# A change to a kernel

A Trainium2 kernel in raw Bass. Each change is traced through the code before it is run; then its result is given, and at the end why.

## The inputs

From the reference program:

~~~python
D_MODEL = 1024
BATCH = 1
SEQ = 512
DEPTH = 2
GRID_W = 64
CTX_LEN = 256
D_MIX = D_MODEL
D_FOURIER = D_MIX // 2
FOURIER_GROUPS = 8
FOURIER_GW = D_FOURIER // FOURIER_GROUPS
D_MLSTM = D_MIX - D_FOURIER
MLSTM_HEADS = 4
MLSTM_HD = D_MLSTM // MLSTM_HEADS
N_GATE = 4 * MLSTM_HEADS
D_IN = D_FOURIER + 2 * D_MLSTM + N_GATE
CONV_K = 3
CHUNK = 128
D_FF = 2816
N_MOD = 9
FFN_RES = 0.5
EPS = 1e-6
kernel_name = "hybrid_fourier_mlstm_macaron_dit"
_drawn_inputs = setup_inputs
def setup_inputs(seed: int = 0) -> dict:
    key = jax.random.key(seed)
    ks = jax.random.split(key, 20)
    nrm = lambda k, shape, s: jax.random.normal(k, shape, jnp.float32) * s
    forget_bias = jnp.linspace(3.0, 6.0, MLSTM_HEADS, dtype=jnp.float32)
    gb = nrm(ks[14], (DEPTH, 4, MLSTM_HEADS), 0.1)
    gb = gb + jnp.stack([jnp.zeros_like(forget_bias), forget_bias,
                         jnp.zeros_like(forget_bias), forget_bias])[None]
    return {
        "x": nrm(ks[0], (BATCH, SEQ, D_MODEL), 1.0),
        "c": nrm(ks[1], (BATCH, D_MODEL), 1.0),
        "ctx": nrm(ks[2], (BATCH, CTX_LEN, D_MODEL), 1.0),
        "c_ctx": nrm(ks[3], (D_MODEL,), 1.0),
        "w_ada": nrm(ks[4], (DEPTH, D_MODEL, N_MOD * D_MODEL), 0.5 * D_MODEL ** -0.5),
        "b_ada": nrm(ks[5], (DEPTH, N_MOD * D_MODEL), 0.02),
        "norm_w": 1.0 + nrm(ks[6], (DEPTH, 6, D_MODEL), 0.05),
        "w_ff_in": nrm(ks[7], (DEPTH, 2, D_MODEL, 2 * D_FF), D_MODEL ** -0.5),
        "w_ff_out": nrm(ks[8], (DEPTH, 2, D_FF, D_MODEL), D_FF ** -0.5),
        "w_in": nrm(ks[9], (DEPTH, D_MODEL, D_IN), D_MODEL ** -0.5),
        "w_fmix": nrm(ks[10], (DEPTH, FOURIER_GROUPS, FOURIER_GW, FOURIER_GW), FOURIER_GW ** -0.5),
        "conv_w": nrm(ks[11], (DEPTH, CONV_K, CONV_K, D_MLSTM), (CONV_K * CONV_K) ** -0.5),
        "conv_b": nrm(ks[12], (DEPTH, D_MLSTM), 0.02),
        "w_qkv": nrm(ks[13], (DEPTH, 3, MLSTM_HEADS, MLSTM_HD, MLSTM_HD), MLSTM_HD ** -0.5),
        "gate_b": gb,
        "mlstm_norm_w": 1.0 + nrm(ks[15], (DEPTH, D_MLSTM), 0.05),
        "w_out": nrm(ks[16], (DEPTH, D_MIX, D_MODEL), D_MIX ** -0.5),
    }
def setup_inputs(seed=0):
    import zlib
    import numpy as np
    out = dict(_drawn_inputs(seed))
    spreads = {}
    factors = {'conv_b': 3.072, 'mlstm_norm_w': 4.469}
    for name, (base, spread) in spreads.items():
        noise = np.random.default_rng([zlib.crc32(name.encode()), seed]).standard_normal(out[name].shape)
        drawn = base * np.exp(spread * noise) if base else spread * noise
        out[name] = __import__('jax').numpy.asarray(drawn.astype(out[name].dtype))
    for name, factor in factors.items():
        out[name] = (out[name] * factor).astype(out[name].dtype)
    return out
~~~

## The kernel

This version passes the check below. Parts that the changes do not touch are left out, as marked.

~~~python
from contextlib import ExitStack, contextmanager
import numpy as np
import concourse.bass as bass
from concourse import mybir
F32 = mybir.dt.float32
F32R = mybir.dt.float32r
BF16 = mybir.dt.bfloat16
ALU = mybir.AluOpType
ACT = mybir.ActivationFunctionType
AX_X = mybir.AxisListType.X
P = 128
D = 1024
KC = D // P
# ... lines 14 to 16 left out
DEPTH = 2
D_FF = 2816
FC = D_FF // P
HEADS, HD = 4, 128
GW = 384
GT = GW // P
SLOT = 2048
HB = 512
# ... lines 25 to 29 left out
HG = FC * GW
A_H = XN
# ... lines 32 to 43 left out
HALVES = 9 * D // HB
# ... lines 45 to 121 left out
def build(nc, x_in, w_ada0, w_ada_t, c_row_in, w_ff_in, w_ff_out, w_in, w_gates, w_out, w_qkv, cvec_in, gate_b_in,
          b_col_in, nw_col_in, nw_out_in, convw_in, convb_in, hn_w_in, fmix_in, dft_l_in, dft_c_in, dft_g_in, tri_in, x_out, gate_out_rows, nm_store, out):
    ctx = ExitStack()
    with ctx:
        def sb(name, shape, dt=F32):
            return ctx.enter_context(nc.sbuf_tensor(name, shape, dt))
# ... lines 128 to 130 left out
        x = sb("x", [P, NT, D])
# ... lines 132 to 147 left out
        acc = sb("acc", [P, 2, HB])
        junk = sb("junk", [P, D], BF16)
        silu_row = sb("silu_row", [P, 2, D])
        ada_col = sb("ada_col", [P, 4, 2])
        gate_row = sb("gate_row", [P, 2, D])
        ident = sb("ident", [P, P])
        mask = sb("mask", [P, 2, P], BF16)
        ident_bf = sb("ident_bf", [P, P], BF16)
        ones = sb("ones", [P, 8])
        cvec = sb("cvec", [P, KC, 2])
        silu_c = sb("silu_c", [P, KC, 2])
        b_col = sb("b_col", [P, DEPTH * HALVES * 4])
# ... lines 160 to 162 left out
        m_scale, m_shift = silu_c, cvec
# ... lines 164 to 168 left out
        eps = ones[:, 1:2]
        ps = ctx.enter_context(nc.psum_tensor("ps", [P, 8, 512], F32))
        def at(off, n):
            return arena[:, off:off + n]
        hid = at(A_H, 2 * HG).rearrange("p (g c w) -> p g c w", g=2, c=FC)
        hid_w = at(A_H, FC * SEQ).rearrange("p (c w) -> p c w", c=FC)
        dummy = at(A_DUMMY, D)
        def hidden(sub, g, c):
            w = sub["groups"][g] * P
            src = hid_w if sub["final"] else hid[:, g]
# ... lines 179 to 198 left out
        def pair_at(par0, i):
            off = (0, 2 * HB, 0, 2 * HB)[i]
            n = HB if i == 3 else 2 * HB
            return [w_all[:, par0 if i < 2 else 1 - par0, a, off:off + n] for a in range(2)]
        def pair_raw(par0, i, r, first):
            if i == 1:
                return s_sum(par0, first)
            return r[:, (0, None, HB, 3 * HB)[i]:(2 * HB, None, 3 * HB, 4 * HB)[i]]
        def s_sum(par0, first):
            if first:
                return at(A_H + 2 * HG // 2 - 2 * HB - 256, 2 * HB).rearrange("p (a n) -> p a n", a=2)
            return w_sum[:, 1 - par0, :, 3 * HB:4 * HB]
# ... lines 211 to 215 left out
        def fast_out(sub, g, f):
            if sub["final"]:
                dst = hid_w[:, f:f + 1, g * sub["wide"]:(g + 1) * sub["wide"]]
            else:
                dst = hid[:, g, f:f + 1, :]
# ... lines 221 to 223 left out
        def scale_unit(k):
            if k == KC - 1:
                return acc[:].rearrange("p a n -> p (a n)")
            return at(A_H + (4 * GW, A_DUMMY - A_H + D, HG, HG + D, HG + 2 * D, HG + 3 * D, HG + KC * HB + 3 * D)[k], D)
        def shift_unit(k):
            if k < 2 * GT:
# ... lines 230 to 235 stand in the diff
        def ys(i):
            return at(A_YS + i * D, D) if i < 3 else at(A_H + HG + KC * HB + (i - 3) * D, D)
        def in_parts(sub, groups):
            if not sub["final"]:
                return [(2 * g, 0, g * GW, GW) for g in groups]
# ... lines 241 to 243 left out
        def gate_out(sub, f, part):
# ... lines 245 to 247 left out
            else:
                src = hid[:, b // 2, bass.ds(f, 1), 0:wd] if not isinstance(f, int) else hid[:, b // 2, f:f + 1, 0:wd]
            return src.rearrange("p a w -> p (a w)")
        mixT = hid
# ... lines 252 to 297 left out
        den = head(8 * NT).rearrange("p (a d t) -> p a d t", a=4, d=2)
        inter_bank, intra_bank, max_bank = (2, 6), (4, 0), (2, 6)
        def hsum(h):
            return convT[:, h, :].rearrange("p (t n) -> p t n", t=NT)
# ... lines 302 to 308 stand in the diff
            "xs_out x_back t_f t_x t_hi t_lo s_add s_sum q_hi q_lo prod snap c11 c12 c22 silu11 "
            "y_sq y_done std1 x_new std2 rs2 xs xT modded xn_hi xn_done "
            "gated gate_in dft_in out_dma dve act_ms act_ms2 "
            "lead_mm lead_sb win_evac mix_const g_cp g_tok g_abs g_exp g_ln g_lf g_b g_r g_rT g_rmx g_rr g_m g_dec g_bc g_rows g_T g_arg g_w nm_hi nm_lo nm_st nm_in nm_sel "
# ... lines 313 to 318 left out
        S["x_first"] = [ctx.enter_context(nc.semaphore(f"s_x_first{i}")) for i in range(GT)]
# ... lines 320 to 348 left out
        def psum_tile(i):
            return ps[:, 2 * i:2 * i + 2, :].rearrange("p b n -> p (b n)")
# ... lines 351 to 374 left out
        def mixer_act(act, sub, split_w, first_out, late_split, load_constants):
# ... lines 376 to 379 left out
            def evac(ch):
                n = n0 + ch // 2 + (1 if ch >= 4 else 0)
                act.wait_ge(S["w_used"], 2 * n + ch % 2 + 1 + START)
                if ch < 4:
                    ins = nc.scalar.activation(xmT[:, ch, GW:TOK], ps[:, ch, 0:GW], ACT.Copy)
                for g in range(2 if ch >= 4 else 0):
                    w, b = sub["groups"][g] * P, ch % 3
                    src = ps[:, b + 3 * g, 0:w] if ctx_out else ps[:, b, g * w:g * w + w]
                    ins = nc.scalar.activation(mixT[:, g, ch - 4, 0:w], src, ACT.Sigmoid if ch >= 8 else ACT.Copy)
                ins.then_inc(S["win_evac"], 1)
            def conv_silu(h):
                act.wait_ge(S["conv"], 4 * m + h + 1)
                nc.scalar.activation(convT[:, h, :], convT[:, h, :], ACT.Silu).then_inc(S["conv_silu"], 1)
            def split(s):
                split_w(n0 + s, (n0 + s) % 2, KC * 16 if s == 2 else SLOT)
            def lead_out(ch, turned):
                act.wait_ge(S["lead_mm"], 4 * m + ch + 1)
                act.wait_ge(S["xT"], sub["xn"] - GT + turned)
                nc.scalar.activation(xmT[:, ch, 0:GW], ps[:, ch, 0:GW], ACT.Copy).then_inc(S["lead_sb"], 1)
# ... lines 399 to 415 left out
            nc.scalar.activation(g_abs, g_abs, ACT.Exp, scale=-1.0).then_inc(S["g_exp"], 1)
            act.wait_ge(S["g_exp"], m + 1)
            nc.scalar.activation(g_abs, g_abs, ACT.Ln, bias=ones[:, 0:1]).then_inc(S["g_ln"], 1)
# ... lines 419 to 443 left out
            def take(dst, src, scale, signal):
                nc.scalar.activation(dst, src, ACT.Copy, scale=scale).then_inc(S[signal], 1)
# ... lines 446 to 458 left out
            def weights(h, d):
# ... lines 460 to 463 left out
                for t in outs[0] + outs[1]:
                    col = scan_col(d, scan_k(d, t), h)
                    ins = nc.scalar.activation(wt[:, d, t, :], ps[:, max_bank[d] + t // GT, (t % GT) * P:(t % GT + 1) * P], ACT.Exp,
                                               bias=r_tok[:, col:col + 1])
                ins.then_inc(S["wt_sb"], 1)
            def deviation(h):
                act.wait_ge(S["hvar"], 4 * m + h + 1)
                nc.scalar.activation(den[:, 0, 0, 0:n_out], mv[:, 0:n_out, 1], ACT.Sqrt, bias=eps[:, 0:1]).then_inc(S["hstd"], 1)
# ... lines 472 to 501 left out
        def mixer_dve(dve, own, sub, split_w, first_out):
# ... lines 503 to 608 left out
            def values(h, d):
                if d == 0:
                    dve.wait_ge(S["qkv_sb"], 4 * (4 * m + h) + 4)
                nc.vector.tensor_tensor(wv[:, d], vtok, wst[:, d, :, h].unsqueeze(2).to_broadcast([P, NT, HV]), ALU.mult).then_inc(S["wv_sb"], 1)
# ... lines 613 to 634 left out
            def gather(h, d):
                md = 2 * (4 * m + h) + d
                parts = [(g, len(outs[g]), num[:, d, g * GT:g * GT + len(outs[g]), :]) for g in range(2)]
# ... lines 638 to 687 left out
            nc.vector.tensor_tensor(nm_pick, ident[0:16, 0:8], ident[0:16, 8:16], ALU.add).then_inc(S["nm_sel"], 1)
# ... lines 689 to 717 left out
        def mixer_pe(pe, sub, turn_late, banks_free):
            mm = nc.tensor.matmul
# ... lines 720 to 769 left out
            mm(ps[0:1, 7, 160:224], ones[:, 0:1], lfs.rearrange("p d k h -> p (d k h)"), start=True, stop=True).then_inc(S["g_b"], 1)
            chunk(6, out_groups)
            pe.wait_ge(S["g_r"], m + 1)
            nc.tensor.transpose(ps[0:64, 7, 224:352], r_tok, ident[:]).then_inc(S["g_rT"], 1)
            chunk(7, out_groups)
            pe.wait_ge(S["g_rmx"], m + 1)
            mm(ps[0:1, 7, 352:416], cols[0:64, 2:3], ident[0:64, 0:64], start=True, stop=True).then_inc(S["g_rr"], 1)
# ... lines 777 to 780 left out
            mm(ps[:, 7, 420:484], ones[0:1, 0:1].to_broadcast([1, P]), dec0, start=True, stop=True).then_inc(S["g_bc"], 1)
# ... lines 782 to 840 left out
            def inter(h, d):
# ... lines 842 to 844 left out
                for t in outs[0] + outs[1]:
                    g, i = t // GT, t % GT
                    ins = mm(ps[:, inter_bank[d] + g, i * HV:(i + 1) * HV], qT[:, t * P:(t + 1) * P], cst[:, d, scan_k(d, t), :],
                             start=True, stop=True)
                ins.then_inc(S["inter_mm"], 1)
            def intra(h, d):
# ... lines 851 to 854 left out
                for t in outs[0] + outs[1]:
                    g, i = t // GT, t % GT
                    ins = mm(ps[:, intra_bank[d] + g, i * HV:(i + 1) * HV], wt[:, d, t, :], vtok[:, t, :], start=True, stop=True)
                ins.then_inc(S["io_mm"], 1)
            def fold_weights(h):
# ... lines 860 to 862 left out
                mm(ps[:, 6, 0:P], dft_g[:, 0:P], fmix_w[:, h, :], start=True, stop=True)
                mm(ps[:, 6, P:2 * P], dft_g[:, P:2 * P], fmix_w[:, h, :], start=True, stop=True).then_inc(S["ab_mm"], 1)
            def dft(h):
# ... lines 866 to 870 left out
                for t in range(NTL):
                    odd = t // 2
                    ins = mm(ps[:, 7, odd * CTX:(odd + 1) * CTX], xab[:, t, :], dft_l[:, t, :], start=(t % 2 == 0), stop=(t % 2 == 1))
                if ctx_out:
                    for t in range(2):
                        ins = mm(ps[:, 6, 0:CTX], xab[:, NTL + t, :], dft_c[:, t, :], start=(t == 0), stop=(t == 1))
                ins.then_inc(S["f_mm"], 1)
            gt = sub["groups"][0]
            def transform(h):
# ... lines 880 to 883 left out
                for b, t0, nt in ((6, 0, NTL), (7, NTL, NT - NTL))[:2 if ctx_out else 1]:
                    for i in range(nt):
                        mm(ps[:, b, i * P:(i + 1) * P], tile(t0 + i), ab[:, i % 2 * P:(i % 2 + 1) * P], start=True, stop=True)
                    ins = mm(ps[0:1, b, P:2 * P], tile(t0 + 1)[:, 0:1], ab[:, 0:P], start=True, stop=True)
# ... lines 888 to 914 left out
        def _(sp):
            loop = plain_loop(sp)
            def load(n, par, src, width=SLOT, split=None):
                if not isinstance(n, int) or n >= 2:
                    sp.wait_ge(S["w_lo"], n - 1 + START)
                dst = raw[par][:, 0:width] if split is None else raw[par][:].rearrange("p (c n) -> p c n", c=split)
                sp.dma_start(dst, src).then_inc(S[f"w_raw{par}"], 16)
            def unit(count, half, u):
                l, h = divmod(half, HALVES)
                sp.wait_ge(S["ada_used"], 2 * count + START)
                src = w_ada_t[l].rearrange("(h u) p k -> u p h k", u=4)[u, :, h, :]
                sp.dma_start(acc[:].rearrange("p a n -> p (a n)"), src).then_inc(S["ada_raw"], 16)
            def shift(k):
                sp.dma_start(shift_unit(k), w_ada0[k]).then_inc(S["shift_raw"][k], 16)
            def scale(k):
                sp.dma_start(scale_unit(k), w_ada_t[0, KC + k]).then_inc(S["scale_raw"][k], 16)
            def load_x(tiles, name):
                for t in tiles:
                    sp.dma_start(x[:, t, :], x_in[t]).then_inc(S[name], 16)
            def maxima_rows(sub):
                m = sub["mix"]
                sp.wait_ge(S["nm_hi"], m + 1)
                sp.wait_ge(S["nm_lo"], m + 1)
                sp.dma_start(nm_store.rearrange("a r n -> r a n"), hj_all[0:64, :, 0, 0:P].bitcast(F32)).then_inc(S["nm_st"], 16)
                sp.wait_ge(S["nm_st"], 16 * (m + 1))
                sp.wait_ge(S["w_used"], 2 * (sub["slot"] + 7) + START)
                for a in range(2):
                    rows = nm_store[a].rearrange("(d k h) n -> d h k n", d=2, h=HEADS)
                    for d, k0, k1, t0 in ((0, 2, 6, 0), (0, 0, 2, 4), (1, 0, 6, 0)):
                        src = rows[d, :, k0:k1, :] if d == 0 else rows[d, :, k1 - 1::-1, :]
                        p0 = 8 * a + 4 * d
                        dst = xn_lo[p0:p0 + 4, KC - 1, t0 * P:(t0 + k1 - k0) * P].bitcast(F32).rearrange("p (k n) -> p k n", n=P)
# ... lines 947 to 967 stand in the diff
                sp.dma_start(dst, src).then_inc(S["consts"], 16)
            for sub in SUBS:
                l, j, n0 = sub["l"], sub["j"], sub["slot"]
                par0 = n0 % 2
                if sub["kind"] == "ffn":
# ... lines 973 to 978 left out
                    for k in ahead:
                        if k + 1 in ahead:
                            load(n0 + k + 1, (par0 + k + 1) % 2, w_ff_in[l, j // 2, k + 1 - LEAD])
                        if k == LEAD and sub["fast"] and sub["st"]:
                            sp.wait_ge(S["xs"], sub["xn"])
                            for t in range(NT):
                                sp.dma_start(x_out[t], x[:, t, :]).then_inc(S["xs_out"], 16)
# ... lines 986 to 990 left out
                else:
                    src = w_in[l].rearrange("(k p) n -> p k n", p=P)
                    for s in range(7):
                        if s == 2:
                            load(n0 + 2, par0, w_gates[l], KC * 16)
                        else:
                            c0 = (D // 2, 3 * D // 4, 0, 0, D // 4, D, 5 * D // 4)[s]
                            load(n0 + s, (par0 + s) % 2, src[:, :, c0:c0 + 256], split=KC)
                    w = w_out[l].rearrange("(s c p) n -> s p c n", c=2, p=P)
                for g in range(len(sub["groups"])):
                    pb = (n0 + sub["in_slots"] + g * sub["k_slots"]) % 2
                    held = None
                    for s, n, par, what, st in out_steps(sub, g, loop, 0):
                        if sub["kind"] == "mix" or g or not isinstance(s, int) or s:
                            load(n, (pb + par) % 2, w[s], split=2)
                        if sub["fast"] and g == 0 and isinstance(s, int) and s == 1:
                            sp.wait_ge(S["prod"], 6 * ST * (sub["st"] + 1) - 1)
                            if sub["st"]:
                                sp.wait_ge(S["xs_out"], 16 * NT * sub["st"])
                            for t in range(NT):
                                sp.dma_start(x[:, t, :], (x_out if sub["st"] else x_in)[t]).then_inc(S["x_back"], 16)
# ... lines 1012 to 1016 left out
            for p_ in range(NTL):
                sp.wait_ge(S["x_new"], SUBS[-1]["y"] + p_ + 1)
                sp.dma_start(out[p_], x[:, p_, :]).then_inc(S["out_dma"], 16)
            sp.wait_ge(S["out_dma"], 16 * NTL)
        @block.gpsimd
        def _(pool):
            nc.gpsimd.memset(ones[:, 0:1], 1.0)
            nc.gpsimd.memset(eps, EPS)
            nc.gpsimd.memset(ident[:], 0.0).then_inc(S["pool_consts"], 1)
            pool.wait_ge(S["pool_consts"], 1)
            nc.gpsimd.affine_select(out=ident[:], in_=ident[:], compare_op=ALU.not_equal, fill=1.0, base=0,
                                    pattern=[[-1, P]], channel_multiplier=1).then_inc(S["pool_consts"], 1)
            steps = Count(pool, S["fold"])
            def fold(sub, h):
# ... lines 1031 to 1044 left out
                nc.gpsimd.tensor_tensor(t_[0], up, down2, ALU.add)
                nc.gpsimd.tensor_tensor(t_[1], down, up2, ALU.add)
                nc.gpsimd.tensor_tensor(t_[2], up, down2, ALU.subtract)
                nc.gpsimd.tensor_tensor(t_[3], down, up2, ALU.subtract)
                for i in range(2):
                    ins = nc.gpsimd.tensor_tensor(spare[i], at_tok(i * q, 1), at_tok(n + i * q, 1), ALU.add)
# ... lines 1051 to 1054 left out
                for i0, a, b, op in ((0, 0, 1, ALU.add), (n, 0, 1, ALU.subtract), (q, 2, 3, ALU.subtract), (n + q, 2, 3, ALU.add)):
# ... lines 1056 to 1060 left out
                if sum(sub["groups"]) == NT:
# ... lines 1062 to 1064 left out
                    steps.mark(nc.gpsimd.tensor_tensor(c2, cx[:, 1:P], cx[:, CTX - 1:P:-1], ALU.add))
# ... lines 1066 to 1073 left out
            def rebuild(sub):
                pool.wait_ge(S["xn_done"], sub["xn"])
                for kh in range(2):
                    hi, lo = x_block(sub, kh, 0)
                    nc.gpsimd.tensor_tensor(t_raw(sub, kh), hi.bitcast(F32), lo.bitcast(F32), ALU.add).then_inc(S["t_x"], 1)
# ... lines 1079 to 1096 left out
            for t in range(GT):
                pool.wait_ge(S["x_first"][t], 16)
# ... lines 1099 to 1112 left out
        def _(act):
            loop = plain_loop(act)
            def split_w(n, par, width=SLOT):
# ... lines 1116 to 1120 left out
                nc.scalar.activation(w_hi[par][:, 0:width], raw[par][:, 0:width], ACT.Copy).then_inc(S["w_hi"], 1)
            def hj(sub, g, c, hs, b):
# ... lines 1123 to 1131 left out
                nc.scalar.activation(split_h(sub, b)[0][:, 0:w], hidden(sub, g, c), ACT.Copy).then_inc(S["hj_hi"], 1)
# ... lines 1133 to 1149 left out
            def prenorm_stat(xi, t, i):
                nc.scalar.activation(dummy, x[:, t, :], ACT.Square, scale=1.0 / 32,
                                     accum_out=stat[:, i, 3:4]).then_inc(S["act_ms2"], 1)
                act.wait_ge(S["act_ms2"], xi + 1)
                nc.scalar.activation(stat[:, i, 4:5], stat[:, i, 3:4], ACT.Sqrt, bias=eps[:, 0:1]).then_inc(S["std2"], 1)
            def prenorm_scale(xi, t, i):
                act.wait_ge(S["rs2"], xi + 1)
                nc.scalar.activation(ys(i), x[:, t, :], ACT.Copy, scale=stat[:, i, 5:6]).then_inc(S["xs"], 1)
            def prenorm_split(xi, t, b):
                act.wait_ge(S["modded"], xi + 1)
                nc.scalar.activation(xn_hi[:, :, t * P:(t + 1) * P], ps[:, b:b + 2, :].rearrange("p b (c w) -> p (b c) w", w=P),
                                     ACT.Copy).then_inc(S["xn_hi"], 1)
            def mean_square(yi, i, src):
                nc.scalar.activation(dummy, src, ACT.Square, scale=1.0 / 32, accum_out=stat[:, i, 0:1]).then_inc(S["y_sq"], 1)
                act.wait_ge(S["y_sq"], yi + 1)
                nc.scalar.activation(stat[:, i, 1:2], stat[:, i, 0:1], ACT.Sqrt, bias=eps[:, 0:1]).then_inc(S["std1"], 1)
# ... lines 1166 to 1168 left out
            def square_y(sub, g, i):
# ... lines 1170 to 1174 left out
                mean_square(sub["y"] + g * sub["groups"][0] + i, i, psum_tile(i))
# ... lines 1176 to 1202 left out
            def gate_store(sub, b):
# ... lines 1204 to 1209 left out
                nc.scalar.activation(rows, ps[0:2 * KC, b, 0:P], ACT.Copy).then_inc(S["gate_sb"], 1)
                act.wait_ge(S["gate_sb"], sub["gate"] + 1)
                act.dma_start(gate_out_rows, rows).then_inc(S["gate_st"], 16)
            def gate_load(sub):
                act.wait_ge(S["gate_st"], 16 * (sub["gate"] + 1))
                src = gate_out_rows.rearrange("(k s) p -> s k p", s=2)
                for s in range(2):
                    act.dma_start(gate_row[:, s, :].rearrange("q (k p) -> q k p", p=P), src[s:s + 1].to_broadcast([P, KC, P])).then_inc(S["gate_in"], 16)
            def first_out(sub):
# ... lines 1219 to 1233 stand in the diff
                nc.scalar.activation(xT_first[:, :, t * P:(t + 1) * P], ps[:, b:b + 2, :].rearrange("p b (c w) -> p (b c) w", w=P),
                                     ACT.Copy).then_inc(S["xT_sb"], 1)
# ... lines 1236 to 1242 stand in the diff
            prenorm_scale(0, 0, 0)
            first_stat(2)
            prenorm_scale(1, 1, 1)
            prenorm_scale(2, 2, 2)
# ... lines 1247 to 1254 stand in the diff
                part = xT_first[:, k, :]
                nc.scalar.activation(part, part, ACT.Identity, scale=scale_col[:, k, 0:1], bias=m_shift[:, k, 0:1]).then_inc(S["first_act"], 1)
                act.wait_ge(S["first_act"], k + 1)
                nc.scalar.activation(xn_hi[:, k, 0:GW], part, ACT.Copy).then_inc(S["first_hi"], 1)
                if k == 2:
                    split_w(1, 1)
            def gate_silu(sub, k, n, f, s, groups):
                act.wait_ge(S["w_used"], n * 2 + 2 + START)
                for part in in_parts(sub, groups):
                    b, col, _, wd = part
                    ins = nc.scalar.activation(gate_out(sub, f, part), ps[:, s * 4 + b, col:col + wd], ACT.Silu)
# ... lines 1266 to 1299 left out
            def late_turned(sub, i):
# ... lines 1301 to 1303 left out
                for k in range(KC):
                    part = ps[:, b + k // 4, (k % 4) * P:(k % 4 + 1) * P]
                    s = 0 if i == 0 else 1
                    ins = nc.scalar.activation(part, part, ACT.Identity, scale=m_scale[:, k, s:s + 1], bias=m_shift[:, k, s:s + 1])
# ... lines 1308 to 1331 left out
            def t_hi(sub, i, a):
                act.wait_ge(S["t_f"], 6 * sub["st"] + a)
                nc.scalar.activation(t_block(sub, i)[0], t_raw(sub, {1: 0, 3: 2, 2: 3, 4: 1}[i]), ACT.Copy).then_inc(S["t_hi"], 1)
            def pair_hi(sub, i, r, first=False):
                par0 = sub["slot"] % 2
                ins = nc.scalar.activation(pair_out(par0, i, 0), pair_raw(par0, i, raw[r], first), ACT.Copy)
                ins.then_inc(S["w_hi" if i == 3 else "q_hi"], 1)
            def copy_out(sub, i, bank_):
                nc.scalar.activation(fast_tmp(sub, i), ps[:, bank_, 0:sub["wide"]], ACT.Copy).then_inc(S["snap"], 1)
            def fast_in(sub):
# ... lines 1342 to 1365 left out
                for q, s in fast_steps(sub, loop, 0):
# ... lines 1367 to 1387 left out
                    nc.scalar.activation(fast_tmp(sub, 2 * s), fast_tmp(sub, 2 * s), ACT.Silu).then_inc(S["silu11"], 1)
# ... lines 1389 to 1395 left out
                    nc.scalar.activation(fast_tmp(sub, 2 * s + 1), fast_tmp(sub, 2 * s + 1), ACT.Silu).then_inc(S["silu"], 1)
# ... lines 1397 to 1400 left out
            for sub in SUBS:
# ... lines 1402 to 1415 left out
                for g in range(len(sub["groups"])):
# ... lines 1417 to 1426 left out
                    done = 0
                    for s, n, par, what, st in out_steps(sub, g, loop, 0):
# ... lines 1429 to 1445 left out
                        if st is not None:
                            stage(sub, 0, st)
                            done = st + 1
# ... lines 1449 to 1456 left out
        def _(dve):
# ... lines 1458 to 1474 left out
            def unit(count, half, u):
# ... lines 1476 to 1479 left out
                for s in range(n_streams):
                    dve.wait_ge(S["ada_used"], count * 2 + (s + START))
                    ins = nc.vector.scalar_tensor_tensor(out=junk[:], in0=acc[:].rearrange("p a n -> p (a n)"), scalar=1.0,
                                                         in1=silu_row[:, s, :], op0=ALU.mult, op1=ALU.mult,
# ... lines 1484 to 1487 left out
            def add_bias(h, hl, src):
                bias = b_col[:, bass.ds(h * 4, 4)].unsqueeze(2).to_broadcast([P, 4, 2])
                dst = vecs[:, bass.ds(hl, 1), :, :].rearrange("p a c s -> p (a c) s")
                nc.vector.tensor_tensor(dst, src, bias, ALU.add).then_inc(S["fin_read"], 1)
# ... lines 1492 to 1494 left out
            def gate_cols(sub):
                h = 6 * sub["j"] + 4
                dve.wait_ge(S["fin_read"], sub["l"] * HALVES + h + 2)
                nw = nw_out[:, sub["l"], sub["j"], :].rearrange("p (a c) -> p a c", a=2).unsqueeze(3).to_broadcast([P, 2, 4, 2])
# ... lines 1499 to 1501 left out
            def make_mod(l, j):
                h = 6 * j
                dve.wait_ge(S["fin_read"], l * HALVES + h + 4)
                nc.vector.tensor_copy(m_shift[:], vecs[:, h:h + 2].rearrange("p a c s -> p (a c) s"))
                own.link(nc.vector.scalar_tensor_tensor(
                    out=m_scale[:], in0=vecs[:, h + 2:h + 4].rearrange("p a c s -> p (a c) s"), scalar=1.0,
                    in1=nw_col[:, l, j, :].unsqueeze(2).to_broadcast([P, KC, 2]), op0=ALU.add, op1=ALU.mult))
# ... lines 1509 to 1511 left out
            def prenorm_mod(xi, t, b):
# ... lines 1513 to 1515 left out
                own.link(nc.vector.tensor_tensor(tile, tile, m_scale[:, :, s].unsqueeze(2).to_broadcast([P, KC, P]), ALU.mult))
                nc.vector.tensor_tensor(tile, tile, m_shift[:, :, s].unsqueeze(2).to_broadcast([P, KC, P]),
                                        ALU.add).then_inc(S["modded"], 1)
# ... lines 1519 to 1523 left out
            def residual(sub, g, i):
                dve.wait_ge(S["y_sq"], sub["y"] + g * sub["groups"][0] + i + 1)
                t = tiles_of(sub)[g][i]
                nc.vector.tensor_tensor(ys(i), psum_tile(i), gate_row[:, 0 if t < NTL else 1, :], ALU.mult).then_inc(S["gated"], 1)
# ... lines 1528 to 1530 left out
                nc.vector.scalar_tensor_tensor(out=x[:, t, :], in0=ys(i), scalar=stat[:, i, 2:3], in1=x[:, t, :],
                                               op0=ALU.mult, op1=ALU.add).then_inc(S["x_new"], 1)
# ... lines 1533 to 1568 left out
                    dve.wait_ge(S["x_back"], 16 * NT * (sub["st"] + 1))
                dve.wait_ge(S["gate_in"], 32 * (sub["gate"] + 1))
                for i in range(sub["groups"][g]):
                    residual(sub, g, i)
            def first_out(sub):
# ... lines 1574 to 1607 stand in the diff
            dve.wait_ge(S["first_lo"], KC)
            for name in ("modded", "xn_hi", "xn_done"):
                dve.sem_inc(S[name], GT)
            def gate_mul(sub, k, f, s, groups):
                dve.wait_ge(S["silu"], k + (sub["proj"] + 1))
# ... lines 1613 to 1617 left out
            def lead(prev, sub):
# ... lines 1619 to 1643 left out
                mod_(2)
                split_w(n0 + 3, 1 - par0)
                lo_(2)
                gate_mul(sub, 2, 2, 0, (0,))
                split_w(n0 + 4, par0)
# ... lines 1649 to 1660 stand in the diff
                for k in range(3, 5):
                    scale_part(k, 1)
                prenorm_rs(GT + 2, GT + 2)
                for k in range(5, KC):
                    scale_part(k, 1)
                dve.wait_ge(S["ada0_used"], 2 * KC)
                own.link(nc.vector.tensor_tensor(scale_col[:, :, 1], scale_sum[:, :, 1], scale_bias, ALU.add))
# ... lines 1668 to 1680 left out
                nc.vector.tensor_copy(ident_bf[:], ident[:])
                nc.vector.tensor_scalar(mask[:], tri, -1.0, -NEG, ALU.add, ALU.mult).then_inc(S["dve_consts"], 1)
# ... lines 1683 to 1699 left out
            def fast_in(sub):
# ... lines 1701 to 1703 left out
                for i in range(2):
                    hi, lo = x_block(sub, i, 1)
                    t_add(sub, i + 1, 2 + i, hi.bitcast(F32), lo.bitcast(F32), ALU.add)
# ... lines 1707 to 1730 left out
                for q in range(ST):
# ... lines 1732 to 1740 left out
                    nc.vector.tensor_tensor(g_h, g_h, ps[:, d, 0:w], ALU.add).then_inc(S["c11"], 1)
# ... lines 1742 to 1747 left out
                    nc.vector.tensor_tensor(p5, p5, ps[:, a, 0:w], ALU.add).then_inc(S["c22"], 1)
# ... lines 1749 to 1753 left out
                    nc.vector.tensor_tensor(u_h, u_h, ps[:, b, 0:w], ALU.add).then_inc(S["c12"], 1)
# ... lines 1755 to 1769 left out
            for sub in SUBS:
# ... lines 1771 to 1786 left out
                for g in range(len(sub["groups"])):
# ... lines 1788 to 1797 left out
                    done = 0
                    for s, n, par, what, st in out_steps(sub, g, own.loop, 0):
# ... lines 1800 to 1809 left out
                        if st is not None:
                            stage(sub, 0, st)
                            done = st + 1
                if sub["final"]:
                    evacuate(sub, 0)
                for s in range(done, norm_stages(sub, 0)):
# ... lines 1816 to 1820 left out
        def _(pe):
            loop = plain_loop(pe)
            mm = nc.tensor.matmul
            pe.sem_inc(S["w_used"], START)
            def project_in(sub, n, par, b, groups=(0, 1)):
# ... lines 1826 to 1828 left out
                for c in range(2):
                    for k in range(KC):
                        for i, (w, xx) in enumerate(((hi, xn_hi), (hi, xn_lo), (lo, xn_hi))):
                            for part, col, t0, wd in in_parts(sub, groups):
                                ins = mm(ps[:, 4 * b + part + c, col:col + wd], w[:, k, c, :], xx[:, k, t0:t0 + wd],
                                         start=(k == 0 and i == 0), stop=(k == KC - 1 and i == 2))
                ins.then_inc(S["w_used"], 2)
            def product(par0, block_, xx, bank_, start):
                i = 2 * (block_ // 2)
                hi, lo = (w[:, (block_ - i) * HB:(block_ - i + 1) * HB] for w in pair_at(par0, block_ // 2))
                for k in range(4):
                    c = slice(k * P, (k + 1) * P)
                    for a, (w, x_) in enumerate(((hi, xx[0]), (hi, xx[1]), (lo, xx[0]))):
                        ins = mm(ps[:, bank_, 0:xx[0].shape[-1]], w[:, c], x_[:, k, :], start=start and k == 0 and a == 0,
# ... lines 1843 to 1867 left out
            def project_out(sub, g, s, n, par, q0, first, last):
# ... lines 1869 to 1872 left out
                def part(i, c):
                    for a, (xx, w) in enumerate(((halves[c][0], hi), (halves[c][0], lo), (halves[c][1], hi))):
                        for hf in range(2):
                            ins = mm(ps[:, 2 * i + hf, :], xx[:, i * P:(i + 1) * P], w[:, c, hf * 512:(hf + 1) * 512],
# ... lines 1877 to 1897 left out
            def gate_rows(sub, b):
# ... lines 1899 to 1902 left out
                nc.tensor.transpose(ps[0:2 * KC, b, 0:P], vecs[:, h:h + 2].rearrange("p a c s -> p (a c s)"), ident[:]).then_inc(S["row_mm"], 1)
            def turn(xi, i, rows, b=6, before=0):
                pe.wait_ge(S["xs"], xi + 1)
                if xi > before:
                    pe.wait_ge(S["xn_done"], xi - before)
                if rows:
                    pe.wait_ge(S["gate_sb"], rows)
                for c in range(KC):
# ... lines 1911 to 1931 stand in the diff
                pe.wait_ge(S["first_lo"], k + 1)
                if k == 0:
                    pe.wait_ge(S["w_lo"], n + 1 + START)
                for c in range(2):
                    for i, (w, xx) in enumerate(((hi, xn_hi), (hi, xn_lo), (lo, xn_hi))):
                        ins = mm(ps[:, 4 * n + c, 0:GW], w[:, k, c, :], xx[:, k, 0:GW], start=(k == 0 and i == 0), stop=(k == KC - 1 and i == 2),
# ... lines 1938 to 1959 stand in the diff
                     turn_bank((sub["l"], sub["j"]), i), min(i, 1))
            def banks_free(sub, k):
                if sub["y"]:
                    pe.wait_ge(S["gated"], sub["y"] - sub["late"] + min(k, sub["late"]))
# ... lines 1964 to 1991 left out
            for sub in SUBS:
# ... lines 1993 to 2012 left out
                for g in range(len(sub["groups"])):
# ... lines 2014 to 2016 left out
                    done = 0
                    for s, n, par, what, st in out_steps(sub, g, loop, 0):
# ... lines 2019 to 2028 left out
                        if st is not None and not sub["final"]:
# ... lines 2030 to 2032 left out
                            done = st + 1
                for s in range(done, norm_stages(sub, 0)):
# ... lines 2035 to 2037 left out
def kernel(x, c, ctx, c_ctx, w_ada, b_ada, norm_w, w_ff_in, w_ff_out, w_in, w_fmix, conv_w, conv_b, w_qkv, gate_b,
# ... lines 2039 to 2059 left out
    group = D // 2 // 8
# ... lines 2061 to 2105 left out
~~~

## The check

Each version is built for the chip and then run in the instruction-level simulator with its race detector on. The run must end, and the outputs must be finite and agree with the reference within bounds. A version can fail by a data race, a semaphore race, a deadlock, NaN or inf, wrong values, a read of memory that it has not written, or a refusal by the build. The simulator fills memory that was never written with NaN and refuses most reads of bytes that still belong to an earlier tile. The race detector takes semaphore waits and drains, with what follows from them, as order. Queue order serves between TensorE's matmuls and transposes, except in the row-tile case below; on another engine it does not order a compute instruction's write after an earlier compute instruction's read, whatever the distance. It also counts as data races, when nothing orders them, two engines on one PSUM bank and 32-partition quadrant, reads included; two matmuls from different row tiles of one tiling mode into one bank and quadrant; and two Pool instructions in which different Q7 cores both read or both write the same 16 partitions, the cores being counted from each operand's start partition. A wait on an engine's compute instruction covers its earlier compute instructions. Most reads of SBUF or PSUM bytes last written under another tensor's name are refused, padding included.

## Change 1, to the kernel above

~~~diff
--- before.py
+++ after.py
@@ -230,6 +230,7 @@
                 block = at(k // GT * KC * TOK, KC * TOK).rearrange("p (k t) -> p k t", k=KC)
                 return block[:, :, GW + k % GT * P:GW + (k % GT + 1) * P]
             return gate_row[:, k - 2 * GT, :].rearrange("p (k n) -> p k n", k=KC)
+        shift_sb = hid[0:2, 0, 0:3, :].rearrange("p c w -> p (c w)")[:, 0:2 * HB].rearrange("p (a n) -> p a n", a=2)
         scale_col = vecs[:, 16:18].rearrange("p a c s -> p (a c) s")
         scale_sum = vecs[:, 2:4].rearrange("p a c s -> p (a c) s")
         scale_bias = vecs[:, 14, :, :].rearrange("p c s -> p (c s)")
@@ -302,7 +303,7 @@
         S = {}
         for name in (
             "c_in silu_one row_spread x_late mod_made mod_act early_consts consts pool_consts ada0_used dve_consts "
-            "shift_mm shift_read scale_one xT_sb first_mod first_act first_hi first_lo "
+            "c_late shift_mm shift_read shift_sb shift_cols scale_one xT_sb first_mod first_act first_hi first_lo "
             "w_raw0 w_raw1 w_hi w_lo w_used "
             "ada_raw ada_used c_row silu_row fin_read gate_cols row_mm gate_sb gate_st silu_c "
             "silu h_done hj_hi hj_lo "
@@ -947,21 +948,24 @@
                         sp.dma_start(dst, src).then_inc(S["nm_in"], 16)
             sp.dma_start(cvec[:], cvec_in).then_inc(S["c_in"], 16)
             shift(0)
+            sp.dma_start(x[:, 0, :], x_in[0]).then_inc(S["x_first"][0], 16)
             shift(1)
-            for t in range(GT):
+            for t in range(1, GT):
                 sp.dma_start(x[:, t, :], x_in[t]).then_inc(S["x_first"][t], 16)
             for dst, src in ((b_col[:], b_col_in), (nw_col[:], nw_col_in)):
                 sp.dma_start(dst, src).then_inc(S["early_consts"], 16)
+            shift(2)
+            shift(3)
             scale(0)
             load(0, 0, w_ff_in[0, 0, 0])
-            shift(2)
             scale(1)
-            shift(3)
+            sp.dma_start(silu_row[:, 1, :], c_row_in[:, 1, :].to_broadcast([P, D])).then_inc(S["c_late"], 16)
             scale(2)
+            for k in range(4, KC):
+                shift(k)
+            scale(3)
             load(1, 1, w_ff_in[0, 0, 1])
-            for k in range(3, KC):
-                if k + 1 < KC:
-                    shift(k + 1)
+            for k in range(4, KC):
                 scale(k)
             load_x(range(GT, NT), "x_late")
             for dst, src in ((nw_out[:], nw_out_in), (convw[:], convw_in), (convb[:], convb_in), (hn_w[:], hn_w_in), (tri, tri_in), (gate_b[:], gate_b_in)):
@@ -1219,15 +1223,11 @@
                 nb = sub["slot"] + sub["in_slots"]
                 for c in range(2):
                     hj(sub, 0, c, 2 * nb + c, nb % 2 * 2 + c)
-            act.dma_start(silu_row[0:1], c_row_in).then_inc(S["c_row"], 16)
+            act.dma_start(silu_row[0:1, 0], c_row_in[:, 0]).then_inc(S["c_row"], 16)
             act.wait_ge(S["c_in"], 16)
             nc.scalar.activation(silu_c[:], cvec[:], ACT.Silu).then_inc(S["silu_c"], 1)
             act.wait_ge(S["c_row"], 16)
-            for s in range(2):
-                nc.scalar.activation(silu_row[0:1, s], silu_row[0:1, s], ACT.Silu).then_inc(S["silu_one"], 1)
-            def row_copy(s):
-                act.wait_ge(S["row_spread"], s + 1)
-                nc.scalar.activation(silu_row[:, s, :], psum_tile(1), ACT.Copy).then_inc(S["silu_row"], 1)
+            nc.scalar.activation(silu_row[0:1, 0], silu_row[0:1, 0], ACT.Silu).then_inc(S["silu_one"], 1)
             def turned_copy(t):
                 act.wait_ge(S["xT"], t + 1)
                 b = first_bank(t)
@@ -1236,7 +1236,8 @@
             def first_stat(t):
                 act.wait_ge(S["x_first"][t], 16)
                 prenorm_stat(t, t, t)
-            row_copy(0)
+            act.wait_ge(S["row_spread"], 1)
+            nc.scalar.activation(silu_row[:, 0, :], psum_tile(1), ACT.Copy).then_inc(S["silu_row"], 1)
             act.wait_ge(S["pool_consts"], 2)
             first_stat(0)
             first_stat(1)
@@ -1247,8 +1248,9 @@
             turned_copy(0)
             split_w(0, 0)
             turned_copy(1)
-            row_copy(1)
             turned_copy(2)
+            act.wait_ge(S["c_late"], 16)
+            nc.scalar.activation(silu_row[:, 1, :], silu_row[:, 1, :], ACT.Silu).then_inc(S["silu_row"], 1)
             act.wait_ge(S["xT_sb"], GT)
             for k in range(KC):
                 act.wait_ge(S["first_mod"], k + 1)
@@ -1574,34 +1576,50 @@
                 nb = sub["slot"] + sub["in_slots"]
                 for c in range(2):
                     hj(sub, 0, c, sub["hj"] + c, 2 * nb + c, nb % 2 * 2 + c)
+            parts = []
             def scale_part(k, s):
                 dve.wait_ge(S["scale_raw"][k], 16)
-                done = s * KC + k
-                if done:
-                    dve.wait_ge(S["ada0_used"], done)
+                if parts:
+                    dve.wait_ge(S["ada0_used"], len(parts))
+                parts.append((k, s))
                 nc.vector.scalar_tensor_tensor(out=junk[:], in0=scale_unit(k), scalar=1.0, in1=silu_row[:, s, :], op0=ALU.mult,
                                                op1=ALU.mult, accum_out=scale_sum[:, k, s:s + 1]).then_inc(S["ada0_used"], 1)
             def first_low(k):
                 dve.wait_ge(S["first_hi"], k + 1)
                 nc.vector.tensor_tensor(xn_lo[:, k, 0:GW], xT_first[:, k, :], xn_hi[:, k, 0:GW].bitcast(F32), ALU.subtract).then_inc(S["first_lo"], 1)
+            turned = set()
+            def shift_rows(i):
+                dve.wait_ge(S["shift_mm"], 4 * i + 4)
+                nc.vector.tensor_copy(shift_sb[:, i, :], ps[0:2, 6 + i, :]).then_inc(S["shift_sb"], 1)
+            def shift_cols(i):
+                if i in turned:
+                    return
+                turned.add(i)
+                dve.wait_ge(S["shift_cols"], i + 1)
+                bias = b_col[:, 4 * i:4 * i + 4].unsqueeze(2).to_broadcast([P, 4, 2])
+                nc.vector.tensor_tensor(m_shift[:, 4 * i:4 * i + 4, :], ps[:, 6 + i, 0:8].rearrange("p (c s) -> p c s", s=2), bias,
+                                        ALU.add).then_inc(S["shift_read"], 1)
+                dve.wait_ge(S["shift_read"], i + 1)
             dve.wait_ge(S["early_consts"], 16 * 2)
             nc.vector.tensor_scalar(scale_bias, b_col[:, KC:2 * KC], 1.0, None, ALU.add).then_inc(S["scale_one"], 1)
             for t in range(GT):
                 prenorm_rs(t, t)
             dve.wait_ge(S["silu_row"], 1)
             dve.wait_ge(S["scale_one"], 1)
+            shift_rows(0)
             for k in range(KC):
                 scale_part(k, 0)
-                dve.wait_ge(S["ada0_used"], k + 1)
+                dve.wait_ge(S["ada0_used"], len(parts))
                 own.link(nc.vector.scalar_tensor_tensor(out=scale_col[:, k, 0:1], in0=scale_sum[:, k, 0:1], scalar=scale_bias[:, k:k + 1],
                                                         in1=nw_col[:, 0, 0, k:k + 1], op0=ALU.add, op1=ALU.mult))
-                dve.wait_ge(S["shift_mm"], k + 1)
-                nc.vector.tensor_scalar(m_shift[:, k, :], ps[:, 6 + k % 2, 0:2], b_col[:, k:k + 1], None, ALU.add).then_inc(S["shift_read"], 1)
-                dve.wait_ge(S["shift_read"], k + 1)
+                shift_cols(k // 4)
                 dve.sem_inc(S["first_mod"], 1)
                 if k:
                     first_low(k - 1)
                 if k == 3:
+                    shift_rows(1)
+                    dve.wait_ge(S["silu_row"], 2)
+                    scale_part(0, 1)
                     split_w(1, 1)
             first_low(KC - 1)
             nc.vector.tensor_copy(m_scale[:, :, 0:1], scale_col[:, :, 0:1]).then_inc(S["mod_made"], 1)
@@ -1649,12 +1667,10 @@
                 gate_mul(sub, 3, 3, 1, (0,))
             def first_lead(sub):
                 bank = [turn_bank((0, 0), i) for i in range(GT)]
-                dve.wait_ge(S["silu_row"], 2)
-                scale_part(0, 1)
+                scale_part(1, 1)
                 prenorm_rs(GT, GT)
-                scale_part(1, 1)
+                scale_part(2, 1)
                 prenorm_rs(GT + 1, GT + 1)
-                scale_part(2, 1)
                 split_w(2, 0)
                 gate_mul(sub, 0, 0, 0, (0,))
                 gate_mul(sub, 1, 1, 1, (0,))
@@ -1911,21 +1927,17 @@
                     ins = nc.tensor.transpose(ps[:, b + c // 4, (c % 4) * P:(c % 4 + 1) * P], ys(i)[:, c * P:(c + 1) * P], ident[:])
                 ins.then_inc(S["xT"], 1)
             pe.wait_ge(S["pool_consts"], 2)
-            def spread(s):
-                pe.wait_ge(S["silu_one"], s + 1)
-                if s:
-                    pe.wait_ge(S["silu_row"], s)
-                for hf in range(2):
-                    ins = mm(ps[:, 2 + hf, :], ones[0:1, 0:1].to_broadcast([1, P]), silu_row[0:1, s, hf * HB:(hf + 1) * HB], start=True, stop=True)
-                ins.then_inc(S["row_spread"], 1)
             def shift(k):
                 pe.wait_ge(S["shift_raw"][k], 16)
-                if k > 1:
-                    pe.wait_ge(S["shift_read"], k - 1)
                 w = shift_unit(k)
                 for kc in range(KC):
-                    ins = mm(ps[:, 6 + k % 2, 0:2], w[:, kc, :], silu_c[:, kc, :], start=(kc == 0), stop=(kc == KC - 1))
+                    ins = mm(ps[0:2, 6 + k // 4, k % 4 * P:(k % 4 + 1) * P], silu_c[:, kc, :], w[:, kc, :], start=(kc == 0), stop=(kc == KC - 1))
                 ins.then_inc(S["shift_mm"], 1)
+            def shift_turn(i):
+                pe.wait_ge(S["shift_sb"], i + 1)
+                for u in range(4):
+                    ins = nc.tensor.transpose(ps[:, 6 + i, 2 * u:2 * u + 2], shift_sb[:, i, u * P:(u + 1) * P], ident[0:2, 0:2])
+                ins.then_inc(S["shift_cols"], 1)
             def first_part(n, k):
                 hi = w_hi[n][:].rearrange("p (c k n) -> p k c n", k=KC, c=2)
                 lo = w_lo[n][:].rearrange("p (c k n) -> p k c n", k=KC, c=2)
@@ -1938,22 +1950,29 @@
                                  skip_group_check=True)
                 if k == KC - 1:
                     ins.then_inc(S["w_used"], 2)
-            spread(0)
+            pe.wait_ge(S["silu_one"], 1)
+            for hf in range(2):
+                ins = mm(ps[:, 2 + hf, :], ones[0:1, 0:1].to_broadcast([1, P]), silu_row[0:1, 0, hf * HB:(hf + 1) * HB], start=True, stop=True)
+            ins.then_inc(S["row_spread"], 1)
             pe.wait_ge(S["silu_c"], 1)
             shift(0)
             shift(1)
             turn(0, 0, 0, first_bank(0), 0)
-            spread(1)
+            shift(2)
             turn(1, 1, 0, first_bank(1), 1)
+            shift(3)
+            shift_turn(0)
             pe.wait_ge(S["xT_sb"], 1)
             turn(2, 2, 0, first_bank(2), 2)
             for k in range(KC):
-                if k + 2 < KC:
-                    shift(k + 2)
+                if k < 4:
+                    shift(k + 4)
+                if k == 3:
+                    shift_turn(1)
                 first_part(0, k)
-                if k > 1:
-                    first_part(1, k - 2)
-            for k in range(KC - 2, KC):
+                if k > 3:
+                    first_part(1, k - 4)
+            for k in range(KC - 4, KC):
                 first_part(1, k)
             def turn_late(sub, i):
                 turn(sub["xn"] - sub["late"] + i, i if sub["y"] else GT + i, sub["gate"],
~~~

### Trace

1. Hunks in order.
- `shift_sb`: a two-partition view of `hid[0:2, 0, 0:3, :]`, 1024 words from A_H, as [2, 2, 512].
- Semaphores `c_late`, `shift_sb`, `shift_cols` are added.
- SP: DMAs are reordered; `silu_row[:, 1, :]` is loaded broadcast under `c_late`.
- ACT: only row 0 goes through `silu_one`/`row_spread`; row 1 gets Silu in place on 128 partitions.
- DVE: `scale_part` counts with `parts`; `shift_rows` and `shift_cols` replace the per-k shift read; scale_part(0,1) moves to k == 3.
- `first_lead`: its stream-1 parts are renumbered.
- PE: shift products become [2, 128] rows in banks 6 and 7, then are transposed; `spread(1)` goes; first_part(1, ·) lags by 4.

2. Is `shift_sb` free? It covers A_H+0..1023. `scale_unit(0)` is at A_H+1536..2559, and units 2 to 6 start at A_H+HG = A_H+8448 or above. `ys(i)` for i >= 3 starts at A_H+HG+4096. `xT_first` (3072 words), A_YS and A_DUMMY are on left-out lines. A 3072-word block starting anywhere from A_H to A_H+1023 would cover part of `scale_unit(0)`, which SP loads without any wait, so that placement is excluded for the passing kernel; unit 1 at A_DUMMY+D likewise excludes A_DUMMY = A_H. A block straddling A_H from below cannot be excluded from print. The next visible writer of hid columns f = 0..2 is `gate_silu`, behind a `w_used` wait; `w_used` rises at first_part(·, 7), later in PE order than both `shift_turn` calls. No visible overlap.

3. Is the product the same? Before, lhsT = w, rhs = silu_c gave out[m, s]. Now lhsT = `silu_c[:, kc, :]` ([128, 2]) and rhs = `w[:, kc, :]` ([128, 128]) give out[s, m]. The Trainium skill gives matmul as lhsT.T @ rhs, so the rows are right. k = 0 goes to bank 6 cols 0:128, k = 3 to 384:512, k = 4 to bank 7 cols 0:128, k = 7 to 384:512. Each group of eight closes before the next starts, so a later `start` clears only bits, not finished data, as the PSUM page states. The transpose of [2, 128] with `ident[0:2, 0:2]` gives [128, 2] at cols 2u:2u+2. DVE reads 0:8 as (c s) and adds `b_col[:, 4i:4i+4]`; the old code added `b_col[:, k]`. Values match.

4. Banks 6 and 7. `shift_rows(0)` waits shift_mm >= 4 and reads bank 6. PE next writes bank 6 in `shift_turn(0)`, behind `shift_sb` >= 1, which that read increments. `shift_cols(0)` reads bank 6 while PE writes bank 7 (shifts 4 to 7) or banks 0, 1, 4, 5. `shift_rows(1)` waits 8, and `shift_turn(1)` waits `shift_sb` >= 2. Does another PE write hit 6 or 7 before the last column read? first_part(0,7) waits first_lo 8, issued by DVE after `shift_cols(1)` and its `shift_read` wait. Closed. The K=2 transposes after K=128 products are ordered by the same semaphore chain, not only by the queue.

5. Turn banks. `first_bank` is left out. The removed spread(1) wrote banks 2 and 3 only, and its removal only frees them. turn(2) still waits xT_sb >= 1. Nothing new is written there.

6. Deadlock trace. DVE: prenorm_rs 0..2, silu_row 1, then `shift_rows(0)` needs shift_mm 4. PE reaches shift(3) after turn(1), needing xs 2, which comes from ACT and rs2 values already issued by DVE. PE then passes `shift_turn(0)` and turn(2) (xT_sb 1 from turned_copy(0)).
Loop k = 0: PE shift(4), then first_part(0,0) waits first_lo 1; DVE gives first_mod 1 after `shift_cols(0)`, and first_low(0) in its k = 1 trip once ACT gives first_hi 1.
k = 3: DVE passes first_low(2), giving first_lo 3, so PE finishes first_part(0,2), issues shift(7), and sits at `shift_turn(1)`. DVE's `shift_rows(1)` then sees shift_mm 8 and releases it.
k = 4: DVE `shift_cols(1)` waits shift_cols 2, issued by PE before first_part(0,3); no PE wait after that precedes it. first_part(1,0) waits w_lo 2 + START, from `split_w(1,1)`, which DVE issues at k == 3. ACT gives w_hi 2 at its k = 2. The last trip, k = 7, runs first_part(1,3), and the tail runs 4..7. No cycle.

7. DVE at k == 3 also waits silu_row >= 2. ACT issues that after turned_copy(2) and c_late 16, before its first_mod loop. The c_late DMA sits behind unwaited SP commands (`load` with n = 0 has no wait). Closed.

8. Counts. `parts` is 4 after k = 3, then 5 with (0,1); k = 4 makes 6, k = 7 makes 9. Each next part waits the current length, so junk is never rewritten early. `first_lead` adds 1..7: total 16, matching `2 * KC`. scale_part(2,1) now precedes prenorm_rs(GT+1), whose inputs are `stat` columns. Closed.

9. Suspicion: `first_mod` used to follow a `shift_read` wait every k, which also covered the `scale_col` write. For k = 1..3 and 5..7 `shift_cols` returns at once, so `dve.sem_inc(S["first_mod"], 1)` rests on `own.link`. Its body is left out. In `prenorm_mod`, `own.link(...)` on tile times scale is directly followed by an add reading the same tile with no other wait, and the Trainium skill says DVE same-engine read-after-write needs a semaphore. So link must increment and wait. The `scale_col` column is complete before ACT is released. `m_shift` columns 0..3 (or 4..7) were awaited in the same group's first trip.

10. Aliases: `m_scale` is `silu_c` and `m_shift` is `cvec`. The first `m_shift` write follows shift_cols 1, hence silu_c 1, hence ACT's read of cvec. The `m_scale` copy follows shift_mm 8, so PE has finished with `silu_c`. ACT reading column 3 while DVE writes 4..7 touches disjoint bytes.

11. `silu_row`: ACT's DMA writes partition 0 row 0 only; SP's writes row 1 on all partitions. ACT's in-place Silu waits c_late; final count stays 2. `c_row` still reaches 16, `silu_one` 1, `row_spread` 1, each with a single printed waiter at that value. `shift_read` now ends at 2; its removed waits were in the rewritten lines, and no other printed wait uses it.

12. DMA coverage: shifts 0,1,2,3,4..7 and scales 0,1,2,3,4..7, each once, each on its own semaphore. Operands: `shift_cols` has one PSUM input, and PSUM writes are 4-byte TensorE output. Three more semaphores cannot be totalled from print, but growth is small.

13. No fault follows from the printed lines. The riskiest access is ACT's read of `scale_col` after the shortened `first_mod` path, closed by `own.link` as evidenced in `prenorm_mod`; next is the `shift_sb` placement, partly on left-out offsets. The forecast is a pass.

Verdict before the run: it passes the check (chance of passing: 82 in 100).

### Result

The version passed the check.

## Why change 1 passed

A near version failed with a data race:

~~~text
RaceCondition: Single-core race (core 0)
WRITE(silu_row) without proper synchronization with prior op WRITE(silu_row) that updates s_c_row to 16, but this WRITE only waited on s_c_row >= 0. Both are SDMA packets (numbered per (queue, engine) ring, over the whole run, in the order their producers registered them): prior is packets on HWDGE queue of Activation (qActDynamicHW) engines 0 (#0 on engine 0); current is packets on HWDGE queue of SP (qSPDynamicHW) engines 0,1,2,3,4,5,6,7,8,9,10,11,12,13,14,15 (#13 on engine 0): different DMA queues, and nothing but a waited semaphore orders packets across queues. Remedy: wait the earlier DMA' [cut]
[cut]
~~~

From that version to this one:

~~~diff
--- before.py
+++ after.py
@@ -1224,5 +1224,5 @@
                 for c in range(2):
                     hj(sub, 0, c, 2 * nb + c, nb % 2 * 2 + c)
-            act.dma_start(silu_row[0:1], c_row_in).then_inc(S["c_row"], 16)
+            act.dma_start(silu_row[0:1, 0], c_row_in[:, 0]).then_inc(S["c_row"], 16)
             act.wait_ge(S["c_in"], 16)
             nc.scalar.activation(silu_c[:], cvec[:], ACT.Silu).then_inc(S["silu_c"], 1)
~~~

The place that could most easily break is `silu_row`, because its two halves are now filled from two DMA queues. SP issues `sp.dma_start(silu_row[:, 1, :], ...)` under `c_late` and waits on nothing from the Activation queue first. The Activation queue's own load is kept to the other half by `act.dma_start(silu_row[0:1, 0], c_row_in[:, 0])`.

In the near version that load was still `act.dma_start(silu_row[0:1], c_row_in)`, which writes both halves of partition 0. SP's broadcast writes row 1 of partition 0 too, so two DMAs wrote the same bytes. The message names exactly this pair: a prior write that brings `s_c_row` to 16 on the HWDGE queue of Activation, and a current write on SP's queue that waited only for `s_c_row >= 0`.

The deciding rule comes from the message, "nothing but a waited semaphore orders packets across queues", and the DMA page agrees that the first DMA's completion semaphore orders two DMAs, while sharing a queue or an engine does not; the message lists engine 0 for both. The passing version adds no wait; it makes the bytes disjoint. The readers are also split: Silu on row 0 waits `c_row` 16, and Silu on row 1 waits `c_late` 16. In the kernel before the change one DMA loaded both rows of partition 0, and ACT's own writes came after its `c_row` wait, so there was no second DMA to race it.

The trace in hindsight. The forecast was right. Step 11 decided it: "ACT's DMA writes partition 0 row 0 only; SP's writes row 1 on all partitions", which is the very difference between the two versions, though the closing step ranked `scale_col` and `shift_sb` as riskier. Recounted: `ada0_used` 9 after k = 7 plus 7 gives 16; `shift_mm` 4 and 8; `shift_read` ends at 2; all hold. Step 2 rested on left-out offsets for `xT_first`, A_YS and A_DUMMY, step 5 on the left-out `first_bank`, and step 9 on the unprinted body of `own.link`; the pass settles these for the check, not for a chip.

To carry over. When one DMA that filled a whole tile is split so that another queue loads part of it, check that the old DMA's destination was narrowed to the remaining bytes, or that a waited semaphore orders the two writes.
